# A change to a kernel

A Trainium2 kernel in Tile. Each change is traced through the code before it is run; then its result is given, and at the end why.

## The inputs

From the reference program:

~~~python
D_MODEL = 1024
BATCH = 1
SEQ = 512
DEPTH = 1
A_HEADS = 8
A_LAT = 128
A_HEAD_DIM = 64
IDX_HEADS = 8
IDX_DIM = 64
TOPK_MAX = 256
B_HEADS = 8
B_KV_HEADS = 2
B_HEAD_DIM = 64
WINDOW = 128
BLOCK = 128
N_BUCKETS = 32
MAX_DISTANCE = 128
N_BIAS_HEADS = A_HEADS + B_HEADS
N_GROUPS = 4
EXPERTS_PER_GROUP = 8
N_EXPERTS = N_GROUPS * EXPERTS_PER_GROUP
EXPERT_TOPK = 2
D_EXPERT = 256
ALPHA = (2 * DEPTH) ** 0.25
BETA = (8 * DEPTH) ** -0.25
LN_EPS = 1e-5
RMS_EPS = 1e-6
IN_WIDTHS = (A_HEADS * A_LAT, A_LAT, IDX_HEADS * IDX_DIM, IDX_DIM, IDX_HEADS,
             B_HEADS * B_HEAD_DIM, B_KV_HEADS * B_HEAD_DIM, B_KV_HEADS * B_HEAD_DIM, D_MODEL, D_MODEL)
IN_WIDTH = (A_HEADS * A_LAT + A_LAT + IDX_HEADS * IDX_DIM + IDX_DIM + IDX_HEADS
            + B_HEADS * B_HEAD_DIM + 2 * B_KV_HEADS * B_HEAD_DIM + 2 * D_MODEL)
kernel_name = "hybrid_dsa_swa_sink_hmoe_deepnorm"
_drawn_inputs = setup_inputs
def setup_inputs(seed: int = 0) -> dict:
    key = jax.random.key(seed)
    ks = jax.random.split(key, 20)
    f32 = jnp.float32
    def nrm(k, shape, scale):
        return jax.random.normal(k, shape, f32) * scale
    a_width = A_HEADS * A_HEAD_DIM
    b_width = B_HEADS * B_HEAD_DIM
    return {
        "x": nrm(ks[0], (BATCH, SEQ, D_MODEL), 1.0),
        "w_in": nrm(ks[1], (DEPTH, D_MODEL, IN_WIDTH), D_MODEL ** -0.5),
        "kv_norm_g": 1.0 + nrm(ks[2], (DEPTH, A_LAT), 0.02),
        "w_uv": nrm(ks[3], (DEPTH, A_HEADS, A_LAT, A_HEAD_DIM), A_LAT ** -0.5),
        "w_branch_a": nrm(ks[4], (DEPTH, a_width, D_MODEL), a_width ** -0.5),
        "sinks": nrm(ks[5], (DEPTH, B_HEADS), 0.5),
        "w_branch_b": nrm(ks[6], (DEPTH, b_width, D_MODEL), b_width ** -0.5),
        "w_out": nrm(ks[7], (DEPTH, D_MODEL, D_MODEL), BETA * D_MODEL ** -0.5),
        "rel_bias": nrm(ks[8], (N_BUCKETS, N_BIAS_HEADS), 0.5),
        "ln1_g": 1.0 + nrm(ks[9], (DEPTH, D_MODEL), 0.02),
        "ln1_b": nrm(ks[10], (DEPTH, D_MODEL), 0.02),
        "w_group": nrm(ks[11], (DEPTH, D_MODEL, N_GROUPS), D_MODEL ** -0.5),
        "b_group": nrm(ks[12], (DEPTH, N_GROUPS), 0.01),
        "w_router": nrm(ks[13], (DEPTH, D_MODEL, N_EXPERTS), D_MODEL ** -0.5),
        "b_router": nrm(ks[14], (DEPTH, N_EXPERTS), 0.01),
        "w_gate": nrm(ks[15], (DEPTH, N_EXPERTS, D_MODEL, D_EXPERT), D_MODEL ** -0.5),
        "w_up": nrm(ks[16], (DEPTH, N_EXPERTS, D_MODEL, D_EXPERT), D_MODEL ** -0.5),
        "w_down": nrm(ks[17], (DEPTH, N_EXPERTS, D_EXPERT, D_MODEL), BETA * D_EXPERT ** -0.5),
        "ln2_g": 1.0 + nrm(ks[18], (DEPTH, D_MODEL), 0.02),
        "ln2_b": nrm(ks[19], (DEPTH, D_MODEL), 0.02),
    }
def setup_inputs(seed=0):
    import zlib
    import numpy as np
    out = dict(_drawn_inputs(seed))
    spreads = {}
    factors = {'kv_norm_g': 8.0,
     'sinks': 161.165,
     'b_group': 18.506,
     'b_router': 23.113,
     'ln2_g': 24.559,
     'ln2_b': 24.033,
     'w_branch_b': 3.843}
    for name, (base, spread) in spreads.items():
        noise = np.random.default_rng([zlib.crc32(name.encode()), seed]).standard_normal(out[name].shape)
        drawn = base * np.exp(spread * noise) if base else spread * noise
        out[name] = __import__('jax').numpy.asarray(drawn.astype(out[name].dtype))
    for name, factor in factors.items():
        out[name] = (out[name] * factor).astype(out[name].dtype)
    return out
~~~

## The kernel

This version passes the check below. Parts that the changes do not touch are left out, as marked.

~~~python
import functools
import math
from contextlib import ExitStack
import concourse.bass as bass
import concourse.tile as tile
from concourse import mybir
from concourse.masks import make_identity
from concourse._compat import with_exitstack
F32 = mybir.dt.float32
F32R = mybir.dt.float32r
BF16 = mybir.dt.bfloat16
I32 = mybir.dt.int32
AF = mybir.ActivationFunctionType
ALU = mybir.AluOpType
AX = mybir.AxisListType
PSUM = bass.MemoryType.PSUM
DRAM = bass.MemoryType.DRAM
P = 128
D = 1024
T = 512
NB = 4
KC = 8
NE = 32
CAP = 64
NEG = -float(2.0 ** 100)
GONE = -3.0e38
ALPHA = 2.0 ** 0.25
LN_EPS = 1e-5
RMS_EPS = 1e-6
PAGES = 20
WARM = 14
OV_AT = 8
LOOP_AT = 15
PRE = [3, 6]
WO_PRE = {9: 8, 15: 16}
ORDER = ["k", "i0", "i1", "i2", "i3", "t0", "t1", "t2", "t3", "K", "b0", "g0", "b1", "g1", "b2", "g2", "b3", "g3",
         "q0", "q1", "q2", "q3", "g4", "q4", "g5", "q5", "g6", "q6", "g7", "q7"] + [f"g{i}" for i in range(8, 16)]
TILES = [n for n in ORDER if n[0] != "t"]
SWA_AT = "g3"
DSA_FILL = (1, 1)
@with_exitstack
def block_kernel(ctx: ExitStack, tc: tile.TileContext, xT, x, w_tm, w_in, w_uv, w_br, w_out, relb, oh,
                 kv_g, sinks, ln1_g, ln1_b, ln1_t, w_rt, b_rt, w_up, w_dn, ln2_g, ln2_b, out):
    nc = tc.nc
    const = ctx.enter_context(tc.tile_pool(name="const", bufs=1))
    dram = ctx.enter_context(tc.tile_pool(name="dram", bufs=1, space=DRAM))
    psum = ctx.enter_context(tc.tile_pool(name="psum", bufs=1, space=PSUM))
    small = ctx.enter_context(tc.tile_pool(name="small", bufs=4))
    pages = ctx.enter_context(tc.tile_pool(name="pages", bufs=1))
    def bank(tag, bufs):
        return psum.tile([P, 512], F32, name=tag, tag=tag, bufs=bufs)
    def mm_bank():
        return bank("mm", 2)
    def qk_bank():
        return bank("qk", 2)
    def tr_bank():
        return bank("tr", 2)
    def pv_bank():
        return bank("pv", 2)
    def page(dt, name):
        return pages.tile([P, 2048], dt, name=name, tag="pg", bufs=PAGES)
    def temp(dt, name, tag="ms"):
        return pages.tile([P, 512], dt, name=name, tag=tag, bufs={"ms": 4, "lg": 6, "pt": 6}[tag])
    def bcast(src, n):
        return bass.AP(tensor=src.tensor, offset=src.offset, ap=[[0, P], [1, n]])
    def split(raw, hi, lo):
        nc.scalar.activation(hi, raw, AF.Copy)
        nc.vector.tensor_sub(lo, raw, hi.bitcast(F32))
    def mm3(o, a, b, start, stop):
        nc.tensor.matmul(o, a[0], b[0], start=start, stop=False)
        nc.tensor.matmul(o, a[0], b[1], start=False, stop=False)
        nc.tensor.matmul(o, a[1], b[0], start=False, stop=stop)
    raws, tiles = {}, {}
    at = {"load": 0, "split": 0}
    def w_load_upto(n):
        while at["load"] < min(n, len(TILES) // 2):
            i = at["load"]
            raws[i] = page(F32, "wraw")
            if i == 0:
                nc.sync.dma_start(raws[i][:, 0:1024], w_in[i][:, 0:1024])
            else:
                nc.sync.dma_start(raws[i], w_in[i])
            at["load"] += 1
    def w_split_upto(n):
        while at["split"] < min(n, len(TILES)):
            i = at["split"]
            w_load_upto(i // 2 + 1)
            hl = page(F32R, "whl")
            split(raws[i // 2][:, (i % 2) * 1024:(i % 2 + 1) * 1024], hl[:, 0:1024], hl[:, 1024:2048])
            v = hl.rearrange("p (s k c) -> p s k c", s=2, k=KC)
            tiles[i] = (v[:, 0], v[:, 1])
            at["split"] += 1
# ... lines 93 to 118 left out
    def fill(n):
        for _ in range(n):
            done.add(next(steps, None))
    def need(name):
        while name not in done:
            fill(1)
    iot = const.tile([P, T], F32, name="iot")
    nc.gpsimd.iota(iot, pattern=[[1, T]], base=1, channel_multiplier=0, allow_small_or_imprecise_dtypes=True)
    part1 = const.tile([P, 1], F32, name="part1")
    nc.gpsimd.iota(part1, pattern=[[0, 1]], base=1, channel_multiplier=1, allow_small_or_imprecise_dtypes=True)
    before = const.tile([P, P], BF16, name="before")
    nc.vector.tensor_scalar(before, iot[:, 0:P], part1, None, op0=ALU.is_gt)
    ones = const.tile([P, P], BF16, name="ones")
    nc.vector.memset(ones, 1.0)
    rank4 = const.tile([P, 4], F32, name="rank4")
    nc.vector.tensor_scalar(rank4, iot[:, 0:4], -1.0, 5.0, op0=ALU.mult, op1=ALU.add)
    info = const.tile([P, NB, 16, 5], BF16, name="info")
# ... lines 136 to 138 left out
    ident = const.tile([P, P], F32, name="ident")
    make_identity(nc, ident)
    identr = const.tile([P, P], F32R, name="identr")
    nc.vector.tensor_copy(identr, ident)
    tri = const.tile([P, P], F32, name="tri")
    nc.gpsimd.memset(tri, 0.0)
    nc.gpsimd.affine_select(out=tri, in_=tri, pattern=[[-1, P]], compare_op=ALU.is_ge, fill=NEG, base=0,
                            channel_multiplier=1)
    warm = temp(BF16, "warm")
    nc.vector.memset(warm, 0.0)
    relx = small.tile([33, 16], F32, name="relx", bufs=1)
# ... lines 150 to 152 left out
    dra = dram.tile([8, 640], F32, name="dra")
    drb = dram.tile([8, 384], F32, name="drb")
    ska = dram.tile([8, P, 256], F32, name="ska")
    skb = dram.tile([8, P, 512], F32, name="skb")
# ... lines 157 to 178 left out
    kvg = const.tile([P, P], F32, name="kvg")
    nc.sync.dma_start(kvg, bcast(kv_g, P))
    snk = const.tile([P, 8], F32, name="snk")
    nc.sync.dma_start(snk, bcast(sinks, 8))
    tmraw = page(F32, "tmraw")
    nc.sync.dma_start(tmraw, w_tm)
    pgV = page(F32, "pgV")
    ckv = pgV[:, 0:512].rearrange("p (b c) -> p b c", b=NB)
    vb = pgV[:, 512:1024].rearrange("p (b c) -> p b c", b=NB)
    widx = const.tile([P, NB, 8], F32, name="widx")
    def stack_heads(src_ps, n, scale, h, dst):
        for s in range(2):
            t = dst[(2 * h + s) // 4][:, ((2 * h + s) % 4) * T:((2 * h + s) % 4) * T + n]
            src = src_ps[s * 64:(s + 1) * 64, :n]
            nc.scalar.activation(t[0:64], src, AF.Copy, scale=scale)
            nc.vector.scalar_tensor_tensor(t[64:128], src, scale, t[0:64].bitcast(F32), op0=ALU.mult,
                                           op1=ALU.subtract)
    def stack_keys(src, t, s):
        a, b = (slice(z * 64, (z + 1) * 64) for z in (s, 1 - s))
        nc.scalar.activation(t[a, 0], src, AF.Copy)
        nc.vector.tensor_sub(t[a, 1], src, t[a, 0].bitcast(F32))
        nc.sync.dma_start(t[b].bitcast(F32), t[a].bitcast(F32))
    pgA = page(F32R, "pgA")
    pgB = page(F32R, "pgB")
    kidx = pgA[:, 0:1024].rearrange("p (s t) -> p s t", s=2)
    ckvT = pgB[:, 0:1024].rearrange("p (s t) -> p s t", s=2)
    ckh = pgB[:, 1024:1536].rearrange("p (b c) -> p b c", b=NB)
    ckl = pgB[:, 1536:2048].rearrange("p (b c) -> p b c", b=NB)
    msk = {3: pgA[:, 1024:1536], 2: pgA[:, 1536:1920], 1: const.tile([P, 256], F32R, name="msk1")}
    wT = temp(F32, "wT")
    tmh = page(F32R, "tmh")
    tml = page(F32R, "tml")
    tmhv = tmh.rearrange("p (k c) -> p k c", k=KC)
    tmlv = tml.rearrange("p (k c) -> p k c", k=KC)
    qs = [page(F32R, "qs") for _ in range(2)]
    raw_kv = temp(F32, "rawkv", "lg")
    ms4 = small.tile([P, NB], F32, name="ms4", bufs=1)
    def post_k(_, ps):
        stack_keys(ps[0:64], kidx, 0)
        nc.scalar.activation(wT[64:72], ps[64:72], AF.Copy, scale=8.0 ** -0.5)
    def post_t(b, ps):
        nc.scalar.activation(raw_kv[:, b * P:(b + 1) * P], ps[:, 0:128], AF.Copy)
        nc.scalar.activation(vb[:, b], ps[:, 128:256], AF.Copy)
        sq = small.tile([P, P], F32, name="sq", bufs=1)
        nc.scalar.activation(sq, raw_kv[:, b * P:(b + 1) * P], AF.Square, accum_out=ms4[:, b:b + 1])
    post["k"] = post_k
    post["i"] = lambda i, ps: stack_heads(ps, 384, 1.0, i, qs)
    post["t"] = post_t
    need("k")
    for a, n, h in ((0, 512, 0), (512, 128, 0), (640, 384, 8)):
        pr = qk_bank()
        nc.tensor.matmul(pr[0:8, 0:n], relx[:, h:h + 8], ohp[0:33, a:a + n], start=True, stop=True)
        nc.vector.tensor_copy(rows[0:8, a:a + n], pr[0:8, 0:n])
    nc.gpsimd.dma_start(dra, rows[0:8, 0:640])
    nc.gpsimd.dma_start(drb, rows[0:8, 640:1024])
    need("i0")
    tp = tr_bank()
    for b in range(NB):
        nc.tensor.transpose(tp[:, b * 8:b * 8 + 8], wT[64:72, b * P:(b + 1) * P], ident[64:72, 64:72])
    nc.vector.tensor_copy(widx, tp[:, 0:32].rearrange("p (b h) -> p b h", b=NB))
    pgS = page(F32, "pgS")
    score = {1: pgS[:, 0:256], 2: pgS[:, 256:640], 3: pgS[:, 640:1152]}
    def index_score(b, h):
        n = (b + 1) * P
# ... lines 243 to 247 left out
        nc.tensor.matmul(ps[:, :n], lh, kidx[:, 1, :n], start=False, stop=True)
        rl = temp(F32, "rl")
        nc.scalar.activation(rl[:, :n], ps[:, :n], AF.Relu, scale=0.125)
        if h == 0:
# ... lines 252 to 265 left out
    def topk_steps():
        for b in range(1, NB):
            acc = score[b]
            for r in range(16):
                mx = small.tile([P, 8], F32, name="mx8")
                nc.vector.max(out=mx, in_=acc)
                yield 1
                nc.vector.match_replace(out=acc, in_to_replace=mx, in_values=acc, imm_value=GONE)
                yield 1
            nc.vector.tensor_scalar(msk[b], acc, -2.0e38, NEG, op0=ALU.is_gt, op1=ALU.mult)
            yield 1
    tk = topk_steps()
    def topk(n):
        for _ in range(n):
            next(tk, 0)
    def spread(n, row, cols, sk):
        per = 2048 // n
        t = [page(F32, "bias") for _ in range(8 // per)]
        nc.scalar.dma_start(sk, bass.AP(tensor=row.tensor, offset=row.offset + P - 1,
                                        ap=[[cols, 8], [-1, P], [1, n]]))
        for j, pg in enumerate(t):
            nc.scalar.dma_start(pg.rearrange("p (h n) -> p h n", h=per),
                                sk[j * per:(j + 1) * per].rearrange("h p n -> p h n"))
        return [t[h // per][:, (h % per) * n:(h % per + 1) * n] for h in range(8)]
    tgs = []
    def post_g(i, ps):
        if i % 4 == 0:
            tgs.append(page(F32, "tg"))
        c = (i % 4) * T
        nc.scalar.activation(tgs[i // 4][:, c:c + T], ps, AF.Tanh, scale=0.5)
    kbs = []
    def post_K(_, ps):
        pgK = page(F32R, "pgK")
        for g in range(2):
            t = pgK[:, g * 1024:(g + 1) * 1024].rearrange("p (s t) -> p s t", s=2)
            stack_keys(ps[g * 64:(g + 1) * 64], t, g)
            kbs.append(t)
    qb = []
    def post_b(i, ps):
        if i % 2 == 0:
            qb.append(page(F32R, "qb"))
        stack_heads(ps, T, 0.125, i, qb)
# ... lines 308 to 312 left out
    for b in range(NB):
        nc.vector.scalar_tensor_tensor(ckv[:, b], raw_kv[:, b * P:(b + 1) * P], ms4[:, b:b + 1], kvg, op0=ALU.mult,
                                       op1=ALU.mult)
        topk(2)
    fill(4)
    tp = tr_bank()
    for b in range(NB):
        nc.tensor.transpose(tp[:, b * P:(b + 1) * P], ckv[:, b], ident)
    nc.scalar.activation(ckvT[:, 0], tp, AF.Copy)
    nc.vector.tensor_sub(ckvT[:, 1], tp, ckvT[:, 0].bitcast(F32))
    tb_bias = spread(256, drb, 384, ska)
    while SWA_AT not in done:
        fill(1)
        topk(1)
    ybh = page(F32R, "ybh").rearrange("p (i t) -> p i t", i=4)
    ybl = page(F32R, "ybl").rearrange("p (i t) -> p i t", i=4)
    def swa_logits(b):
        n = P if b == 0 else 2 * P
        per = 512 // n
        m8 = small.tile([P, 8], F32, name="m8")
        Ls = []
        for c in range(8 // per):
            psq = qk_bank()
            L = temp(F32, "Lb", "lg")
            for ii in range(per):
                h = c * per + ii
                o = psq[:, ii * n:(ii + 1) * n]
                lh = qb[h // 4][:, (h % 4) * T + b * P:(h % 4) * T + (b + 1) * P]
                ks = slice((b + 1) * P - n, (b + 1) * P)
                nc.tensor.matmul(o, lh, kbs[h // 4][:, 0, ks], start=True, stop=False)
                nc.tensor.matmul(o, lh, kbs[h // 4][:, 1, ks], start=False, stop=True)
            for ii in range(per):
                h = c * per + ii
                Ls.append(L[:, ii * n:(ii + 1) * n])
                nc.vector.tensor_tensor_reduce(Ls[h], psq[:, ii * n:(ii + 1) * n], tb_bias[h][:, 256 - n:], 1.0,
                                               snk[:, h:h + 1], ALU.add, ALU.max, m8[:, h:h + 1])
            fill(1)
            topk(1)
        return Ls, m8
    def swa_probs(b, Ls, m8):
        s8 = small.tile([P, 8], F32, name="s8a")
        nm = small.tile([P, 8], F32, name="nm")
        nc.vector.tensor_scalar(nm, m8, -1.0, None, op0=ALU.mult)
        se = small.tile([P, 8], F32, name="se")
        nc.vector.tensor_add(se, nm, snk)
        for h in range(8):
            nc.scalar.activation(Ls[h], Ls[h], AF.Exp, bias=nm[:, h:h + 1], accum_out=s8[:, h:h + 1])
        nc.scalar.activation(se, se, AF.Exp)
        nc.vector.tensor_add(s8, s8, se)
        nc.vector.reciprocal(s8, s8)
        for h in range(8):
            nc.scalar.activation(Ls[h], Ls[h], AF.Copy, scale=s8[:, h:h + 1])
    def swa_out(b, Ls):
        n = P if b == 0 else 2 * P
        py = pv_bank()
        parts = [(s, g) for s in range(n // P) for g in range(2)]
        pts = {}
        def turn(s, g):
            tp = tr_bank()
            for i in range(4):
                nc.tensor.transpose(tp[:, i * P:(i + 1) * P], Ls[g * 4 + i][:, s * P:(s + 1) * P], ident)
            pt = temp(F32, "ptb", "pt")
            if g == 0:
                nc.scalar.activation(pt, tp, AF.Copy)
            else:
                nc.vector.tensor_copy(pt, tp)
            pts[s, g] = pt
        turn(*parts[0])
        for x in range(len(parts)):
            if x + 1 < len(parts):
                turn(*parts[x + 1])
            fill(1)
# ... lines 385 to 393 left out
    def post_q(h, o):
        if h % 2 == 0:
            ql[h // 2] = page(F32R, "ql").rearrange("p (h s t) -> p h s t", h=2, s=2)
        t = ql[h // 2][:, h % 2]
        nc.scalar.activation(t[:, 0], o, AF.Copy, scale=sc)
        nc.vector.scalar_tensor_tensor(t[:, 1], o, sc, t[:, 0].bitcast(F32), op0=ALU.mult, op1=ALU.subtract)
    post["q"] = post_q
    lg = {0: swa_logits(0)}
    swa_probs(0, *lg[0])
    for b in range(NB):
        if b + 1 < NB:
            lg[b + 1] = swa_logits(b + 1)
            swa_probs(b + 1, *lg[b + 1])
        fill(1)
        topk(2)
        swa_out(b, lg.pop(b)[0])
    topk(200)
    ta_bias = spread(512, dra, 640, skb)
    yah = page(F32R, "yah").rearrange("p (i t) -> p i t", i=4)
    yal = page(F32R, "yal").rearrange("p (i t) -> p i t", i=4)
    split(ckv, ckh, ckl)
    def dsa_logits(h):
        t = ql[h // 2][:, h % 2]
        La, Lb_, Lc = (temp(F32, "La", "lg") for _ in range(3))
        Ls = {0: La[:, 0:128], 1: La[:, 128:384], 2: Lb_[:, 0:384], 3: Lc}
        m4 = small.tile([P, 4], F32, name="ma4")
        for b in range(NB):
            n = (b + 1) * P
            c0 = P if b == 1 else 0
            if b != 1:
                psq = qk_bank()
            o = psq[:, c0:c0 + n]
            tq = slice(b * P, (b + 1) * P)
            nc.tensor.matmul(o, t[:, 0, tq], ckvT[:, 0, :n], start=True, stop=False)
            nc.tensor.matmul(o, t[:, 0, tq], ckvT[:, 1, :n], start=False, stop=False)
            if b:
                nc.tensor.matmul(o, identr, msk[b], start=False, stop=False)
            nc.tensor.matmul(o, t[:, 1, tq], ckvT[:, 0, :n], start=False, stop=True)
            nc.vector.tensor_tensor_reduce(Ls[b], o, ta_bias[h][:, T - n:], 1.0, -3.0e38, ALU.add, ALU.max,
                                           m4[:, b:b + 1])
            if b:
                fill(DSA_FILL[0])
        s4 = small.tile([P, 4], F32, name="sa4")
        nm = small.tile([P, 4], F32, name="nma")
        nc.vector.tensor_scalar(nm, m4, -1.0, None, op0=ALU.mult)
        for b in range(NB):
            nc.scalar.activation(Ls[b], Ls[b], AF.Exp, bias=nm[:, b:b + 1], accum_out=s4[:, b:b + 1])
        nc.vector.reciprocal(s4, s4)
        for b in range(NB):
            if b < 2:
                nc.vector.tensor_scalar(Ls[b], Ls[b], s4[:, b:b + 1], None, op0=ALU.mult)
            else:
                nc.scalar.activation(Ls[b], Ls[b], AF.Copy, scale=s4[:, b:b + 1])
        return Ls
    wuv = pgV[:, 1024:1536].rearrange("p (h d) -> p h d", h=8)
    nc.scalar.dma_start(wuv, w_uv.rearrange("p (h d) -> p h d", h=8))
    oTs = {}
    def dsa_out(h, Ls):
        po = pv_bank()
        grps = ((0,), (1,), (2, 3))
        pts = {}
        def turn(g):
            tp = tr_bank()
            w = 0
            for s in g:
                for b in range(s, NB):
                    nc.tensor.transpose(tp[:, w:w + P], Ls[b][:, s * P:(s + 1) * P], ident)
                    w += P
            ph, pl = temp(F32R, "ptah", "pt"), temp(F32R, "ptal", "pt")
            nc.scalar.activation(ph[:, :w], tp[:, :w], AF.Copy)
            nc.vector.tensor_sub(pl[:, :w], tp[:, :w], ph[:, :w].bitcast(F32))
            pts[g] = (ph, pl)
        turn(grps[0])
        for x in range(3):
# ... lines 468 to 472 left out
            for s in grps[x]:
                n = (NB - s) * P
                mm3(po[:, s * P:], (ckh[:, s], ckl[:, s]), (ph[:, c:c + n], pl[:, c:c + n]), s == 0, s == 3)
                c += n
        oT = temp(F32, "oT")
        nc.scalar.activation(oT, po, AF.Copy)
        oTs[h] = oT
    def dsa_up(i):
        pu = pv_bank()
        for s in range(2):
            nc.tensor.matmul(pu[s * 64:(s + 1) * 64], wuv[:, 2 * i + s], oTs[2 * i + s], start=True, stop=True)
        nc.scalar.activation(yah[:, i], pu, AF.Copy)
        nc.vector.tensor_sub(yal[:, i], pu, yah[:, i].bitcast(F32))
    need("q0")
    lg = {0: dsa_logits(0)}
    for h in range(8):
        if h + 1 < 8:
            need(f"q{h + 1}")
            lg[h + 1] = dsa_logits(h + 1)
        if h and h % 2 == 0:
            dsa_up(h // 2 - 1)
        dsa_out(h, lg.pop(h))
    fill(2)
    dsa_up(3)
# ... lines 497 to 500 left out
    def br_prep(j):
        if j < 8:
            if j % 2 == 0:
                braws[j // 2] = page(F32, "braw")
                nc.sync.dma_start(braws[j // 2], w_br[j // 2])
            bhl = page(F32R, "bhl")
            split(braws[j // 2][:, (j % 2) * 1024:(j % 2 + 1) * 1024], bhl[:, 0:1024], bhl[:, 1024:2048])
            bhls[j] = bhl.rearrange("p (z s k c) -> p z s k c", z=2, s=2, k=4)
    woraw = {}
    def wo_load(i):
        woraw[i] = page(F32, "woraw")
        nc.sync.dma_start(woraw[i], w_out[i])
    def wo_prep(i):
        hi, lo = page(F32R, "woh"), page(F32R, "wol")
        raw = woraw.pop(i)
        for z in range(2):
            c = slice(z * 1024, (z + 1) * 1024)
            split(raw[:, c], hi[:, c], lo[:, c])
        for k in range(KC):
            wo[i, k] = (hi[:, k * 256:(k + 1) * 256], lo[:, k * 256:(k + 1) * 256])
# ... lines 521 to 525 left out
    def load_pieces(n):
        for e, q in pieces[loaded["n"]:n]:
            t = page(F32, "wexp")
            if q < 2:
                nc.sync.dma_start(t, w_up[e, q])
                ups.setdefault(e, []).append(t)
            else:
                nc.sync.dma_start(t, w_dn[e])
                dns[e] = t
        loaded["n"] = max(n, loaded["n"])
    sel = const.tile([P, NB, NE], BF16, name="sel")
    wts = const.tile([P, NB, NE], F32, name="wts")
    key = const.tile([P, NB, NE], F32, name="key")
    lgt = const.tile([P, NB, 36], F32, name="lgt")
    lgm = const.tile([P, NB, NE], F32, name="lgm")
    tops = const.tile([P, 2, NB], F32, name="tops")
    wrt = const.tile([P, KC, 36], F32, name="wrt")
    nc.sync.dma_start(wrt, w_rt.rearrange("p (k c) -> p k c", k=KC))
    ln1c = const.tile([P, 2, KC], F32, name="ln1c")
    nc.sync.dma_start(ln1c, ln1_t.rearrange("p (z k) -> p z k", z=2))
    cst = const.tile([P, 2, 36], F32, name="cst")
    def route_consts():
        brt = temp(F32, "brt")[:, 0:36]
        nc.sync.dma_start(brt, bcast(b_rt, 36))
        bw = temp(F32, "bw")[:, 0:KC * 36].rearrange("p (k c) -> p k c", k=KC)
        nc.vector.tensor_tensor(bw, wrt, ln1c[:, 1, :, None].to_broadcast([P, KC, 36]), ALU.mult)
        nc.vector.tensor_tensor(wrt, wrt, ln1c[:, 0, :, None].to_broadcast([P, KC, 36]), ALU.mult)
        one = temp(F32, "one")[:, 0:P]
        nc.vector.memset(one, 1.0)
        pc = qk_bank()
        for z, w_ in enumerate((wrt, bw)):
            for k in range(KC):
                nc.tensor.matmul(pc[:, z * 36:(z + 1) * 36], one, w_[:, k], start=(k == 0), stop=(k == KC - 1))
        nc.vector.tensor_copy(cst[:, 0], pc[:, 0:36])
        nc.vector.tensor_add(cst[:, 1], pc[:, 36:72], brt)
# ... lines 561 to 601 left out
    def stats(z, st, q):
        nc.vector.bn_stats(st[:, q], z[:, q * T:(q + 1) * T])
    def deviation(st, eps):
        mv = small.tile([P, 2], F32, name="mv")
        nc.vector.bn_aggr(mv, st)
        rs = small.tile([P, 1], F32, name="rs")
        nc.vector.tensor_scalar(rs, mv[:, 1:2], eps, None, op0=ALU.add)
        nc.scalar.activation(rs, rs, AF.Sqrt)
        nc.vector.reciprocal(rs, rs)
        return mv, rs
    def normalise(z, mv, rs):
        sh = small.tile([P, 1], F32, name="sh")
        nc.vector.scalar_tensor_tensor(sh, mv[:, 0:1], -1.0, rs, op0=ALU.mult, op1=ALU.mult)
        nc.scalar.activation(z, z, AF.Identity, scale=rs, bias=sh)
    def scale_shift(z, mv, rs, g, shared=False):
        for q in range(2):
            c = slice(q * T, (q + 1) * T)
            e = nc.gpsimd if shared and q else nc.vector
            if shared:
                e.tensor_mul(z[:, c], z[:, c], g[:, c])
                e.tensor_add(z[:, c], z[:, c], g[:, D + q * T:D + (q + 1) * T])
            else:
                e.scalar_tensor_tensor(z[:, c], z[:, c], mv[:, 0:1], g[:, c], op0=ALU.subtract, op1=ALU.mult)
                e.scalar_tensor_tensor(z[:, c], z[:, c], rs, g[:, D + q * T:D + (q + 1) * T], op0=ALU.mult,
                                       op1=ALU.add)
    plg = qk_bank()[:, 0:NB * 36].rearrange("p (b c) -> p b c", b=NB)
    xts = {}
    def router_turn(b, q):
        tp = tr_bank()
        for k in range(2):
            c = (q * 2 + k) * P
            nc.tensor.transpose(tp[:, k * P:(k + 1) * P], acc[b][:, c:c + P], ident)
        xt = temp(F32, "x1T")
        nc.scalar.activation(xt[:, 0:256], tp[:, 0:256], AF.Copy)
        xts[b, q] = xt
    def router_part(b, q):
        xt = xts.pop((b, q))
        for k in range(2):
            nc.tensor.matmul(plg[:, b], xt[:, k * P:(k + 1) * P], wrt[:, q * 2 + k],
                             start=(b == 0 and q == 0 and k == 0), stop=(q == 3 and k == 1), skip_group_check=True)
    def route(b, mv, rs):
        r = small.tile([P, 4], F32, name="rr", bufs=2)
        nc.vector.tensor_scalar(r[:, 0:1], mv[:, 0:1], -1.0, None, op0=ALU.mult)
        lg = lgt[:, b]
        nc.vector.scalar_tensor_tensor(lg, cst[:, 0], r[:, 0:1], plg[:, b], op0=ALU.mult, op1=ALU.add)
        nc.vector.scalar_tensor_tensor(lg, lg, rs, cst[:, 1], op0=ALU.mult, op1=ALU.add)
        gm = tops[:, 0, b:b + 1]
        nc.vector.tensor_reduce(gm, lg[:, 0:4], axis=AX.X, op=ALU.max)
        gv = small.tile([P, 4], F32, name="gv", bufs=2)
        nc.vector.scalar_tensor_tensor(gv, lg[:, 0:4], gm, rank4, op0=ALU.is_equal, op1=ALU.mult)
        nc.vector.tensor_reduce(r[:, 1:2], gv, axis=AX.X, op=ALU.max)
        nc.vector.tensor_scalar(gv, gv, r[:, 1:2], NEG, op0=ALU.is_lt, op1=ALU.mult)
        nc.vector.tensor_tensor(lgm[:, b].rearrange("p (g e) -> p g e", g=4),
                                lg[:, 4:36].rearrange("p (g e) -> p g e", g=4),
                                gv[:, :, None].to_broadcast([P, 4, 8]), ALU.add)
        mx = small.tile([P, 16], F32, name="mx16", bufs=2)
# ... lines 658 to 660 left out
        s32 = small.tile([P, NE], F32, name="s32", bufs=2)
# ... lines 662 to 664 left out
    def queue(b):
        pp = qk_bank()
        for bb in range(b):
            nc.tensor.matmul(pp[:, 0:NE], ones, sel[:, bb], start=(bb == 0), stop=False)
        nc.tensor.matmul(pp[:, 0:NE], before, sel[:, b], start=(b == 0), stop=True)
        nc.vector.scalar_tensor_tensor(key[:, b], pp[:, 0:NE], 1.0, sel[:, b], op0=ALU.add, op1=ALU.mult)
    def route_weights():
        eg = small.tile([P, NB, 4], F32, name="eg", bufs=1)
        nc.vector.tensor_tensor(eg, lgt[:, :, 0:4], tops[:, 0, :, None].to_broadcast([P, NB, 4]), ALU.subtract)
        nc.scalar.activation(eg, eg, AF.Exp)
        nc.vector.tensor_tensor(wts, lgm, tops[:, 1, :, None].to_broadcast([P, NB, NE]), ALU.subtract)
        nc.scalar.activation(wts, wts, AF.Exp)
        r = small.tile([P, 2, NB], F32, name="wr", bufs=1)
# ... lines 678 to 681 left out
        nc.vector.reciprocal(r[:, 0], r[:, 0])
        nc.vector.tensor_tensor(wts, wts, r[:, 0, :, None].to_broadcast([P, NB, NE]), ALU.mult)
        wp = small.tile([P, NB, 16], F32, name="wp", bufs=1)
        nc.vector.tensor_add(wp, wts[:, :, 0:16], wts[:, :, 16:32])
# ... lines 686 to 689 left out
    tok = const.tile([P, 16], F32, name="tok")
    wsl = const.tile([P, 16], F32, name="wsl")
    idx = const.tile([P, 16], I32, name="idx")
    def slots(i0, i1):
        pi = qk_bank()
        for i in range(i0, i1):
            G = temp(BF16, "G")[:, 0:T].rearrange("p (b s) -> p b s", b=NB)
            kv = key.rearrange("p b (s e) -> p b s e", s=2)[:, :, :, i:i + 1]
            nc.vector.tensor_tensor(G.rearrange("p b (s c) -> p b s c", s=2),
                                    iot[:, None, None, 0:CAP].to_broadcast([P, NB, 2, CAP]),
                                    kv.to_broadcast([P, NB, 2, CAP]), ALU.is_equal)
            for b in range(NB):
                nc.tensor.matmul(pi[:, i * 8:i * 8 + 5], G[:, b], info[:, b, i], start=(b == 0), stop=(b == NB - 1))
        v = small.tile([P, 16, 8], F32, name="sl", bufs=1)
# ... lines 704 to 710 left out
    x1d = dram.tile([T, D], F32, name="x1d")
    first = {0: [pv_bank(), pv_bank()]}
    def places_of(i, b):
        G = temp(F32, "G1")[:, 0:P]
        kv = key[:, b].rearrange("p (s e) -> p s e", s=2)[:, :, i:i + 1]
        nc.vector.tensor_tensor(G.rearrange("p (s c) -> p s c", s=2), iot[:, None, 0:CAP].to_broadcast([P, 2, CAP]),
                                kv.to_broadcast([P, 2, CAP]), ALU.is_equal)
        return G
    def first_gather(i, b):
        G = places_of(i, b)
        for k in range(KC):
            nc.tensor.matmul(first[i][k // 4][:, (k % 4) * P:(k % 4 + 1) * P], acc[b][:, k * P:(k + 1) * P], G,
                             start=(b == 0 and k % 4 == 0), stop=(b == NB - 1 and k % 4 == 3), skip_group_check=True)
    sts = [small.tile([P, 2, 6], F32, name="st") for _ in range(NB)]
    def normed(b):
        mv, rs = deviation(sts[b], LN_EPS)
        route(b, mv, rs)
        normalise(acc[b], mv, rs)
        scale_shift(acc[b], mv, rs, g1, True)
        nc.gpsimd.dma_start(x1d[b * P:(b + 1) * P], acc[b])
    units = [(q, b) for q in range(2) for b in range(NB)] + [(q, b) for b in range(NB) for q in (2, 3)]
    due = {}
    def later(n, f, *args):
        due.setdefault(n, []).append((f, args))
    for n in range(len(units) + 6):
        if n < len(units):
            q, b = units[n]
            if n in (4, 6):
# ... lines 739 to 757 left out
        for f, args in due.pop(n, ()):
            f(*args)
        if n == len(units) + 2:
            first[1] = [mm_bank(), mm_bank()]
            for b in range(3):
                first_gather(1, b)
    first_gather(1, 3)
    def gather(ix, m=P):
        pg = page(F32, "xg")
        nc.gpsimd.memset(pg[:, 0:D], 0.0)
        nc.gpsimd.indirect_dma_start(out=pg[0:m, 0:D], out_offset=None, in_=x1d[:, :],
                                     in_offset=bass.IndirectOffsetOnAxis(ap=ix, axis=0),
                                     bounds_check=T - 1, oob_is_err=False)
        return pg
    def evac_x(banks, o):
        r = []
        for q in range(2):
            c = o[:, q * T:(q + 1) * T]
            nc.scalar.activation(c, banks[q], AF.Copy)
            r += [c[:, k * P:(k + 1) * P] for k in range(4)]
        return r
    def transposed(pg):
        banks = []
        for q in range(2):
            tp = tr_bank()
            for k in range(4):
                c = (q * 4 + k) * P
                nc.tensor.transpose(tp[:, k * P:(k + 1) * P], pg[:, c:c + P], ident)
            banks.append(tp)
        return evac_x(banks, pg[:, D:2 * D])
    def run(parts, n):
        for _ in range(n):
            if parts:
                parts.pop(0)()
    def up_proj(xt, up, ph=None, parts=()):
        n = len(up)
        m = n * CAP
        ph = ph or mm_bank()
        for k in range(KC):
            for s in range(n):
                nc.tensor.matmul(ph[s * 64:(s + 1) * 64], xt[k][:, s * 64:(s + 1) * 64],
                                 up[s][k // 4][:, (k % 4) * T:(k % 4 + 1) * T], start=(k == 0), stop=(k == KC - 1))
            if k >= 2:
                run(parts, 1)
        h = temp(F32, "h")
        nc.scalar.activation(h[:m, 0:256], ph[:m, 0:256], AF.Silu)
        nc.vector.tensor_mul(h[:m, 0:256], h[:m, 0:256], ph[:m, 256:512])
        return h
    def turn_hidden(h, n, parts=()):
        m = n * CAP
        tp = tr_bank()
        for f in range(2):
            nc.tensor.transpose(tp[:, f * m:(f + 1) * m], h[:m, f * P:(f + 1) * P], ident[:m, :m])
        hT = temp(F32, "hT")
        nc.scalar.activation(hT[:, 0:2 * m], tp[:, 0:2 * m], AF.Copy)
        run(parts, KC)
        return hT
    def down_half(hT, dn, hf):
        m = len(dn) * CAP
        py = pv_bank()
        for f in range(2):
            for s in range(len(dn)):
                c = f * m + s * 64
                nc.tensor.matmul(py[s * 64:(s + 1) * 64], hT[:, c:c + 64],
                                 dn[s][:, f * D + hf * T:f * D + (hf + 1) * T], start=(f == 0), stop=(f == 1))
        return py[:m]
    def down_proj(h, dn, w_, parts=()):
        m = len(dn) * CAP
        hT = turn_hidden(h, len(dn), parts)
        r = []
        for hf in range(2):
            py = down_half(hT, dn, hf)
            yh_, yl_ = temp(F32R, "yh", ("lg", "pt")[hf]), temp(F32R, "yl", ("lg", "pt")[hf])
            nc.scalar.activation(yh_[:m], py, AF.Copy, scale=w_)
            nc.vector.scalar_tensor_tensor(yl_[:m], py, w_, yh_[:m].bitcast(F32), op0=ALU.mult, op1=ALU.subtract)
            r.append((yh_[:m], yl_[:m]))
        return r
    def places(tk_, m):
        ct = temp(F32R, "ct", "pt")
        nc.vector.tensor_scalar(ct[:m], iot[:m], tk_, None, op0=ALU.is_equal)
        return ct[:m]
    def combine(ct, y):
        def part(hf, b):
            pc = qk_bank()
            for z in range(2):
                nc.tensor.matmul(pc, ct[:, b * P:(b + 1) * P], y[hf][z], start=(z == 0), stop=(z == 1))
            a = acc[b][:, hf * T:(hf + 1) * T]
            nc.vector.tensor_add(a, a, pc)
        return [functools.partial(part, hf, b) for hf in range(2) for b in range(NB)]
    cnt = const.tile([P, NE], F32, name="cnt")
    ovt = const.tile([P, NE], F32, name="ovt")
    ovi = const.tile([P, NE], F32, name="ovi")
    ovk = const.tile([P, 4, NB], F32, name="ovk")
    novi = const.tile([P, 1], I32, name="novi")
    jc = const.tile([P, 1], F32, name="jc")
    tv = const.tile([P, NB, 2], F32, name="tv")
    for b in range(NB):
        nc.vector.tensor_scalar(tv[:, b, 0:1], part1, float(b * P), None, op0=ALU.add)
    nc.vector.memset(tv[:, :, 1:2], 1.0)
    nc.vector.memset(jc, 1.0)
    def overflow_tiles():
        pn = mm_bank()
        for b in range(NB):
            nc.tensor.matmul(pn[:, 0:NE], ones, sel[:, b], start=(b == 0), stop=(b == NB - 1))
        nc.vector.tensor_copy(cnt, pn[:, 0:NE])
        nc.vector.tensor_scalar(ovt, cnt, float(CAP), None, op0=ALU.is_gt)
        for m in range(2, T // CAP):
            nc.vector.scalar_tensor_tensor(ovt, cnt, float(m * CAP), ovt, op0=ALU.is_gt, op1=ALU.add)
        with nc.allow_low_precision("small whole numbers"):
            nc.vector.tensor_reduce(novi, ovt, axis=AX.X, op=ALU.add)
        o = small.tile([P, NE], F32, name="ov", bufs=1)
        nc.vector.memset(o, 1.0)
        nc.vector.tensor_tensor_scan(ovi, o, ovt, 0.0, op0=ALU.mult, op1=ALU.add)
        nc.vector.tensor_sub(o, ovi, ovt)
        nc.vector.tensor_scalar(o, o, float(CAP), -float(CAP), op0=ALU.mult, op1=ALU.add)
        g = small.tile([P, NB, NE], F32, name="ovg", bufs=1)
        nc.vector.tensor_tensor(g, key, o[:, None, :].to_broadcast([P, NB, NE]), ALU.add)
        nc.vector.scalar_tensor_tensor(g, key, float(CAP), g, op0=ALU.is_gt, op1=ALU.mult)
        nc.vector.tensor_reduce(ovk[:, 0], g, axis=AX.X, op=ALU.max)
        nc.vector.tensor_reduce(ovk[:, 1], g, axis=AX.X, op=ALU.add)
        nc.vector.tensor_sub(ovk[:, 1], ovk[:, 1], ovk[:, 0])
        w2 = small.tile([P, NB, NE], F32, name="ovw", bufs=1)
        for z in range(2):
            nc.vector.tensor_tensor(w2, g, ovk[:, z, :, None].to_broadcast([P, NB, NE]), ALU.is_equal)
            nc.vector.tensor_mul(w2, w2, wts)
            nc.vector.tensor_reduce(ovk[:, 2 + z], w2, axis=AX.X, op=ALU.add)
    def overflow_tile(j):
        o = small.tile([P, NE], F32, name="ov", bufs=1)
        nc.vector.tensor_scalar(o, ovi, j, None, op0=ALU.is_le)
        ef = small.tile([P, 1], F32, name="ef", bufs=1)
        nc.vector.tensor_reduce(ef, o, axis=AX.X, op=ALU.add)
        ei = small.tile([P, 1], I32, name="ei", bufs=1)
        nc.vector.tensor_scalar(ei, ef, float(NE - 1), None, op0=ALU.min)
        er = nc.values_load(ei[0:1, 0:1], engines=[mybir.EngineType.SP], min_val=0, max_val=NE - 1)
        jt = small.tile([P, 1], F32, name="jt", bufs=1)
        if isinstance(j, float):
            nc.vector.memset(jt, j * CAP)
        else:
            nc.vector.tensor_scalar(jt, j, float(CAP), None, op0=ALU.mult)
        kk = small.tile([P, 2, NB], F32, name="ovkk", bufs=1)
        nc.vector.tensor_scalar(kk, ovk[:, 0:2], jt, None, op0=ALU.subtract)
        og, ow = (temp(F32, "og").rearrange("p (z b c) -> p z b c", z=2, b=NB) for _ in range(2))
        nc.vector.tensor_tensor(og, iot[:, None, None, 0:CAP].to_broadcast([P, 2, NB, CAP]),
                                kk[:, :, :, None].to_broadcast([P, 2, NB, CAP]), ALU.is_equal)
        nc.vector.tensor_tensor(ow, og, ovk[:, 2:4, :, None].to_broadcast([P, 2, NB, CAP]), ALU.mult)
        so = small.tile([P, 3], F32, name="ovs", bufs=1)
        for c, m_ in enumerate((og, ow)):
            po = mm_bank()
            for b in range(NB):
                for z in range(2):
                    nc.tensor.matmul(po[0:CAP, 0:2], m_[:, z, b], tv[:, b], start=(b == 0 and z == 0),
                                     stop=(b == NB - 1 and z == 1))
            nc.vector.tensor_copy(so[0:CAP, c:c + 1], po[0:CAP, c:c + 1])
        nc.vector.tensor_scalar(so[0:CAP, 2:3], so[0:CAP, 0:1], 0.0, 4096.0, op0=ALU.is_equal, op1=ALU.mult)
        io = small.tile([P, 1], I32, name="ovi_", bufs=1)
        nc.vector.scalar_tensor_tensor(io[0:CAP], so[0:CAP, 0:1], -1.0, so[0:CAP, 2:3], op0=ALU.add, op1=ALU.add)
        pg = gather(io[0:CAP, 0:1], CAP)
        up = [page(F32, "wup") for _ in range(2)]
        dn = page(F32, "wdn")
        for q in range(2):
            nc.sync.dma_start(up[q], w_up[bass.ds(er, 1), q].rearrange("o p n -> (o p) n"))
        nc.sync.dma_start(dn, w_dn[bass.ds(er, 1)].rearrange("o p n -> (o p) n"))
        return pg, [up], [dn], so[0:CAP, 0:1], so[0:CAP, 1:2]
    xg0 = page(F32, "xg0")
    xt = {i: evac_x(first[i], xg0[:, i * D:(i + 1) * D]) for i in range(2)}
# ... lines 923 to 927 left out
    def stage(w):
        if w == "ov":
            jobs[w] = overflow_tile(0.0)
        else:
            pg = None
            load_pieces(6 * w + 6)
            if w >= 2:
                pg = gather(idx[:, w:w + 1])
            es = (w, w + 16)
            jobs[w] = (pg, [ups[e] for e in es], [dns[e] for e in es], tok[:, w:w + 1], wsl[:, w:w + 1])
    for w in work[:2]:
        stage(w)
    slots(2, 4)
    stage(work[2])
    late = []
    for n, w in enumerate(work):
        if n % 2 == 0 and 4 + n < 16:
            slots(4 + n, 6 + n)
        if n == 2:
            overflow_tiles()
        if n + 3 < len(work):
            stage(work[n + 3])
        if n + 3 == len(work):
            g2 = page(F32, "ln2")
            nc.sync.dma_start(g2[:, 0:D], bcast(ln2_g, D))
            nc.sync.dma_start(g2[:, D:2 * D], bcast(ln2_b, D))
        if w == LOOP_AT:
            nov = nc.values_load(novi[0:1, 0:1], min_val=0, max_val=15)
            with tc.For_i(1, nov, 1):
                pg, up, dn, tk_, w_ = overflow_tile(jc)
                y = down_proj(up_proj(transposed(pg), up), dn, w_)
                run(combine(places(tk_, CAP), y), 8)
                nc.vector.tensor_scalar(jc, jc, 1.0, None, op0=ALU.add)
        pg, up, dn, tk_, w_ = jobs.pop(w)
        h = up_proj(xt.pop(w), up, None if n else pv_bank(), late)
        if n + 1 < len(work):
            ct = places(tk_, len(up) * CAP)
            if work[n + 1] not in xt:
                xt[work[n + 1]] = transposed(jobs[work[n + 1]][0])
            late = combine(ct, down_proj(h, dn, w_, late))
    run(late, 8)
    zs = page(F32, "zs")
    pz = [qk_bank() for _ in range(2)]
    for b in range(NB):
        G = places_of(15, b)
        for hf in range(2):
            nc.tensor.matmul(pz[hf], G, acc[b][:, hf * T:(hf + 1) * T], start=(b == 0), stop=(b == NB - 1))
    for hf in range(2):
        nc.scalar.activation(zs[:, hf * T:(hf + 1) * T], pz[hf], AF.Copy)
    ins = small.tile([P, 2, NB, 2], F32, name="ins", bufs=1)
    k15 = key.rearrange("p b (s e) -> p b s e", s=2)[:, :, :, 15]
    nc.vector.tensor_scalar(ins[:, 0], k15, float(CAP), None, op0=ALU.is_le)
    nc.vector.scalar_tensor_tensor(ins[:, 0], k15, 0.0, ins[:, 0], op0=ALU.is_gt, op1=ALU.mult)
    nc.vector.tensor_reduce(ins[:, 1, :, 0], ins[:, 0], axis=AX.X, op=ALU.add)
    nc.vector.tensor_scalar(ins[:, 1, :, 1], tv[:, :, 0], -1.0, None, op0=ALU.add)
    idl = small.tile([P, NB], I32, name="idl", bufs=1)
    nc.vector.scalar_tensor_tensor(idl, ins[:, 1, :, 0], 4096.0, ins[:, 1, :, 1], op0=ALU.mult, op1=ALU.add)
    def store(rows, ix):
        nc.gpsimd.indirect_dma_start(out=out[:, :], out_offset=bass.IndirectOffsetOnAxis(ap=ix, axis=0), in_=rows,
                                     in_offset=None, bounds_check=T - 1, oob_is_err=False)
    def finish(z, ix, shared):
        st = small.tile([P, 2, 6], F32, name="st")
        for q in range(2):
            stats(z, st, q)
        mv, rs = deviation(st, LN_EPS / ALPHA ** 2)
        if shared:
            normalise(z, mv, rs)
        scale_shift(z, mv, rs, g2, shared)
        store(z, ix)
    hT = turn_hidden(h, 2)
    for hf in range(2):
        z = zs[:, hf * T:(hf + 1) * T]
        nc.vector.scalar_tensor_tensor(z, down_half(hT, dn, hf), w_, z, op0=ALU.mult, op1=ALU.add)
    for b in range(NB):
        finish(acc[b], idl[:, b:b + 1], True)
    finish(zs[:, 0:D], idx[:, 15:16], False)
def _buckets(dist):
    import numpy as np
    n = np.maximum(dist, 0)
    nf = np.maximum(n, 1).astype(np.float32)
    large = 16 + (np.log(nf / np.float32(16)) / np.float32(math.log(8.0)) * np.float32(16)).astype(np.int32)
    return np.where(n < 16, n, np.minimum(large, 31))
def _layout(i):
    import numpy as np
# ... lines 1012 to 1017 left out
    def cols(a, n):
        return w[:, a:a + n]
    r["w_tm"] = c(np.concatenate([cols(1024, P), cols(2376, P)], 1).reshape(KC, P, 256)
                  .transpose(1, 0, 2)).reshape(P, KC * 256)
    at = {"i": 1152, "b": 1736, "q": 0, "K": 2248}
    def tile_cols(n):
        if n == "k":
            return np.concatenate([cols(1664, 64)] + [cols(1728, 8)] * 8, 1)
        j = int(n[1:] or 0)
        return cols(2504 + j % 2 * D + j // 2 * P, P) if n[0] == "g" else cols(at[n[0]] + j * P, P)
    tl = [tile_cols(n) for n in TILES]
    tl = np.stack(tl).reshape(17, 2, KC, P, P)
# ... lines 1030 to 1052 left out
    r["b_rt"] = c(np.concatenate([i["b_group"][0], i["b_router"][0]]))
    up = np.stack([i["w_gate"][0], i["w_up"][0]], 2).reshape(NE, 2, 4, P, 512)
    r["w_up"] = c(up.transpose(0, 1, 3, 2, 4)).reshape(NE, 2, P, 2048)
    r["w_dn"] = c(i["w_down"][0].reshape(NE, 2, P, D).transpose(0, 2, 1, 3)).reshape(NE, P, 2048)
    return r
_INS = ["xT", "x", "w_tm", "w_in", "w_uv", "w_br", "w_out", "relb", "oh", "kv_g", "sinks", "ln1_g", "ln1_b", "ln1_t",
        "w_rt", "b_rt", "w_up", "w_dn", "ln2_g", "ln2_b"]
def kernel(**inputs):
# ... lines 1061 to 1067 left out
    for name in _INS:
        a = laid[name]
        arrays[f"in_{name}_dram"] = a
        args.append(nc.dram_tensor(f"in_{name}_dram", a.shape, mybir.dt.from_np(a.dtype), kind="ExternalInput").ap())
    args.append(nc.dram_tensor("out_0_dram", (T, D), F32, kind="ExternalOutput").ap())
    with _tile.TileContext(nc) as tc:
        block_kernel(tc, *args)
    r = _run(nc, [arrays], core_ids=[0])
    return r.results[0]["out_0_dram"].reshape(1, T, D)
~~~

## The check

Each version is built for the chip and then run in the instruction-level simulator with its race detector on. The run must end, and the outputs must be finite and agree with the reference within bounds. A version can fail by a data race, a semaphore race, a deadlock, NaN or inf, wrong values, a read of memory that it has not written, or a refusal by the build. The simulator fills memory that was never written with NaN and refuses most reads of bytes that still belong to an earlier tile. Tile gives a tile its slot at its first write; tiles of one tag take their slots in the order in which the code first writes them, while other ready work may be reordered; a deadlock over slots is found when the kernel is built. The race detector takes semaphore waits and drains, with what follows from them, as order. Queue order serves between TensorE's matmuls and transposes, except in the row-tile case below; on another engine it does not order a compute instruction's write after an earlier compute instruction's read, whatever the distance. It also counts as data races, when nothing orders them, two engines on one PSUM bank and 32-partition quadrant, reads included; two matmuls from different row tiles of one tiling mode into one bank and quadrant; and two Pool instructions in which different Q7 cores both read or both write the same 16 partitions, the cores being counted from each operand's start partition. A wait on an engine's compute instruction covers its earlier compute instructions. Most reads of SBUF or PSUM bytes last written under another tensor's name are refused, padding included.

## Change 1, to the kernel above

~~~diff
--- before.py
+++ after.py
@@ -60,7 +60,7 @@
     def page(dt, name):
         return pages.tile([P, 2048], dt, name=name, tag="pg", bufs=PAGES)
     def temp(dt, name, tag="ms"):
-        return pages.tile([P, 512], dt, name=name, tag=tag, bufs={"ms": 4, "lg": 6, "pt": 6}[tag])
+        return pages.tile([P, 512], dt, name=name, tag=tag, bufs={"ms": 4, "pt": 5}[tag])
     def bcast(src, n):
         return bass.AP(tensor=src.tensor, offset=src.offset, ap=[[0, P], [1, n]])
     def split(raw, hi, lo):
@@ -204,14 +204,14 @@
     ckvT = pgB[:, 0:1024].rearrange("p (s t) -> p s t", s=2)
     ckh = pgB[:, 1024:1536].rearrange("p (b c) -> p b c", b=NB)
     ckl = pgB[:, 1536:2048].rearrange("p (b c) -> p b c", b=NB)
-    msk = {3: pgA[:, 1024:1536], 2: pgA[:, 1536:1920], 1: const.tile([P, 256], F32R, name="msk1")}
+    msk = {3: pgA[:, 1024:1536], 2: pgA[:, 1536:1920], 1: pgA[:, 0:256]}
     wT = temp(F32, "wT")
     tmh = page(F32R, "tmh")
     tml = page(F32R, "tml")
     tmhv = tmh.rearrange("p (k c) -> p k c", k=KC)
     tmlv = tml.rearrange("p (k c) -> p k c", k=KC)
     qs = [page(F32R, "qs") for _ in range(2)]
-    raw_kv = temp(F32, "rawkv", "lg")
+    raw_kv = pgV[:, 1536:2048]
     ms4 = small.tile([P, NB], F32, name="ms4", bufs=1)
     def post_k(_, ps):
         stack_keys(ps[0:64], kidx, 0)
@@ -219,7 +219,7 @@
     def post_t(b, ps):
         nc.scalar.activation(raw_kv[:, b * P:(b + 1) * P], ps[:, 0:128], AF.Copy)
         nc.scalar.activation(vb[:, b], ps[:, 128:256], AF.Copy)
-        sq = small.tile([P, P], F32, name="sq", bufs=1)
+        sq = temp(F32, "sq")[:, 0:P]
         nc.scalar.activation(sq, raw_kv[:, b * P:(b + 1) * P], AF.Square, accum_out=ms4[:, b:b + 1])
     post["k"] = post_k
     post["i"] = lambda i, ps: stack_heads(ps, 384, 1.0, i, qs)
@@ -331,9 +331,10 @@
         per = 512 // n
         m8 = small.tile([P, 8], F32, name="m8")
         Ls = []
+        pgL = page(F32, "Lb")
         for c in range(8 // per):
             psq = qk_bank()
-            L = temp(F32, "Lb", "lg")
+            L = pgL[:, c * 512:(c + 1) * 512]
             for ii in range(per):
                 h = c * per + ii
                 o = psq[:, ii * n:(ii + 1) * n]
@@ -414,8 +415,8 @@
     split(ckv, ckh, ckl)
     def dsa_logits(h):
         t = ql[h // 2][:, h % 2]
-        La, Lb_, Lc = (temp(F32, "La", "lg") for _ in range(3))
-        Ls = {0: La[:, 0:128], 1: La[:, 128:384], 2: Lb_[:, 0:384], 3: Lc}
+        pgL = page(F32, "La")
+        Ls = {0: pgL[:, 0:128], 1: pgL[:, 128:384], 2: pgL[:, 512:896], 3: pgL[:, 1024:1536]}
         m4 = small.tile([P, 4], F32, name="ma4")
         for b in range(NB):
             n = (b + 1) * P
@@ -827,7 +828,7 @@
         r = []
         for hf in range(2):
             py = down_half(hT, dn, hf)
-            yh_, yl_ = temp(F32R, "yh", ("lg", "pt")[hf]), temp(F32R, "yl", ("lg", "pt")[hf])
+            yh_, yl_ = temp(F32R, "yh", "pt"), temp(F32R, "yl", "pt")
             nc.scalar.activation(yh_[:m], py, AF.Copy, scale=w_)
             nc.vector.scalar_tensor_tensor(yl_[:m], py, w_, yh_[:m].bitcast(F32), op0=ALU.mult, op1=ALU.subtract)
             r.append((yh_[:m], yl_[:m]))
@@ -870,13 +871,12 @@
         nc.vector.tensor_tensor_scan(ovi, o, ovt, 0.0, op0=ALU.mult, op1=ALU.add)
         nc.vector.tensor_sub(o, ovi, ovt)
         nc.vector.tensor_scalar(o, o, float(CAP), -float(CAP), op0=ALU.mult, op1=ALU.add)
-        g = small.tile([P, NB, NE], F32, name="ovg", bufs=1)
+        g, w2 = (temp(F32, "ovg")[:, 0:NB * NE].rearrange("p (b e) -> p b e", b=NB) for _ in range(2))
         nc.vector.tensor_tensor(g, key, o[:, None, :].to_broadcast([P, NB, NE]), ALU.add)
         nc.vector.scalar_tensor_tensor(g, key, float(CAP), g, op0=ALU.is_gt, op1=ALU.mult)
         nc.vector.tensor_reduce(ovk[:, 0], g, axis=AX.X, op=ALU.max)
         nc.vector.tensor_reduce(ovk[:, 1], g, axis=AX.X, op=ALU.add)
         nc.vector.tensor_sub(ovk[:, 1], ovk[:, 1], ovk[:, 0])
-        w2 = small.tile([P, NB, NE], F32, name="ovw", bufs=1)
         for z in range(2):
             nc.vector.tensor_tensor(w2, g, ovk[:, z, :, None].to_broadcast([P, NB, NE]), ALU.is_equal)
             nc.vector.tensor_mul(w2, w2, wts)
@@ -952,6 +952,7 @@
             nc.sync.dma_start(g2[:, 0:D], bcast(ln2_g, D))
             nc.sync.dma_start(g2[:, D:2 * D], bcast(ln2_b, D))
         if w == LOOP_AT:
+            run(late, 8)
             nov = nc.values_load(novi[0:1, 0:1], min_val=0, max_val=15)
             with tc.For_i(1, nov, 1):
                 pg, up, dn, tk_, w_ = overflow_tile(jc)
@@ -961,10 +962,10 @@
         pg, up, dn, tk_, w_ = jobs.pop(w)
         h = up_proj(xt.pop(w), up, None if n else pv_bank(), late)
         if n + 1 < len(work):
-            ct = places(tk_, len(up) * CAP)
             if work[n + 1] not in xt:
                 xt[work[n + 1]] = transposed(jobs[work[n + 1]][0])
-            late = combine(ct, down_proj(h, dn, w_, late))
+            y = down_proj(h, dn, w_, late)
+            late = combine(places(tk_, len(up) * CAP), y)
     run(late, 8)
     zs = page(F32, "zs")
     pz = [qk_bank() for _ in range(2)]
~~~

### Trace

1. Hunks in order.
- `temp`: tag "lg" (6 slots) is removed, and "pt" goes from 6 to 5 slots.
- `msk[1]` moves from a const tile to `pgA[:, 0:256]`, overlapping `kidx[:, 0]`.
- `raw_kv` moves to `pgV[:, 1536:2048]`.
- `sq` becomes an "ms" temp.
- `swa_logits`: one "pg" page per call holds the logits.
- `dsa_logits`: one "pg" page per call holds `Ls`.
- `down_proj`: all four of `yh_`, `yl_` use "pt".
- `overflow_tiles`: `g` and `w2` become two "ms" temps.
- `run(late, 8)` is added before the `For_i` at `w == LOOP_AT`.
- `places` moves after `down_proj`, so `ct` ("pt") is written after `y`.

2. Leftover "lg" use. The printed uses are `rawkv`, `Lb`, `La` and `yh`/`yl`, and the diff edits all four. No printed call passes "lg" afterwards. SBUF use shrinks by 7 × 2 KiB plus the small tiles.

3. `msk[1]` over `kidx`. `kidx = pgA[:, 0:1024]`, so columns 0:256 are the high half of the keys for tokens 0..255. The overwrite is `tensor_scalar(msk[1], acc, ...)`, which comes after 32 yields of `topk_steps` for b=1.
- Is an `index_score` traced after that write? Its call sites (lines 252 to 265) are left out.
- They lie above `def topk_steps`. The printed `topk` calls start at the `ckv` loop (`topk(2)` four times, 8 steps), so step 33 falls in the `while SWA_AT not in done` loop or later.
- The `post` entries printed are k, i, t, and none of them calls `index_score`.
- Both accesses are to the same tile `pgA`, so Tile draws the write-after-read edge from the matmul reads and from the `stack_keys` DMA.
- The dtype is F32R, as before, and the shape [128, 256] matches `o` for b=1, where n=256.
On the printed lines the overwrite follows the last read.

4. `raw_kv` in `pgV`. `ckv` takes 0:512, `vb` 512:1024, `wuv` 1024:1536 and `raw_kv` 1536:2048, so the four are disjoint. `post_t` writes block b before `Square` and the `ckv` loop read it, all under the name `pgV`. The first write of `pgV` is still in `post_t(0)`.

5. `sq` on "ms" (4 slots). It is written once and never read, so it is released after its own activation. Other "ms" tiles near it are `warm`, `wT` (last read by the transposes after `need("i0")`) and the `rl` tiles. `rows` and `ohp` come from left-out lines, and their printed reads end before `need("i0")`. The "t" steps come after i3 in ORDER, so none of these holds a slot against `sq`.

6. SWA page. For b=0, n=128 and per=4, so c=0,1 write columns 0:1024, and `turn` reads s=0 only. For b≥1, n=256 and per=2, so c=0..3 write all 2048 columns. Two calls are live at once (`lg[b]` and `lg[b+1]`), which adds two "pg" slots.
- Named pages live then: `pgV`, `pgA`, `pgB`, `pgS`, the bias page (per=8, 1 page), `pgK`, `qb` ×2, `ybh`, `ybl`, `tg` 1–2, `ql` up to a few, `pgL` ×2.
- That is 13 to 17 of 20, plus the x and weight stream pages.
The total cannot be formed from the printed lines.

7. DSA page. `Ls` occupies 0:128, 128:384, 512:896 and 1024:1536, with widths 128, 256, 384, 512 = (b+1)·128. Each is fully written by `tensor_tensor_reduce` before it is read. The gaps are never read.
- Live pages: `pgV`, `pgA`, `pgB`, bias ×2 (per=4), `ybh`, `ybl`, `yah`, `yal`, `tg` up to 4, `ql` up to 4, `pgL` ×2. That is up to 19 before stream pages.
- By then `ql[0]` is freed after head 1 and `tg[3]` appears only at g12, so the peak is lower, about 17.
This is tight against `PAGES = 20`. The stream lookahead that decides it is left out.

8. "pt" with 5 slots in `swa_out` and `dsa_out`. `swa_out` holds 2 at a time.
- `dsa_out` writes ph0, pl0 and then, by the pattern of `pts`, the next group one ahead: ph1, pl1.
- ph2 takes the fifth slot, and pl2 needs the slot of pl0 or ph0.
- Lines 468–472 are left out. With a lookahead of one, `mm3` of group 0 is traced before `turn(grps[2])` and needs only ph0 and pl0, so the slot frees.
- The next head's ph0 needs a slot freed by `mm3` of group 0 or 1 of the previous head, traced earlier.

9. "pt" in the expert loop. Each trip now writes yh0, yl0, yh1, yl1, ct, which is exactly 5 tiles, all read by the 8 `combine` parts kept in `late`. Can the next trip's yh0 be traced before those parts?
- Trip n+1: `up_proj(..., late)` runs one part for each k=2..7, which is 6 parts.
- `down_proj(h, dn, w_, late)` calls `turn_hidden`, whose `run(parts, KC)` runs the last 2 parts.
- Only after that comes `temp(F32R, "yh", "pt")`.
All readers of the old five tiles precede the new writes, and the parts need only "qk" banks and `acc`.
- Trip 0: `late` is empty, and the earlier "pt" tiles belong to SWA and DSA.
- The "ov" job has m=64 and writes and reads `[:m]` only.
- Last trip: `up_proj` runs 6 parts, and `run(late, 8)` runs the rest.
With `places` left before `down_proj`, a sixth tile would have been live, and the moved line removes that case.

10. The dynamic loop. The body writes yh0, yl0, yh1, yl1 and then `places(tk_, CAP)`, so it needs all 5 slots. `run(late, 8)` before the loop empties `late` in place, so the previous expert's five tiles have no reader after the loop. The following `up_proj` and `down_proj` get an empty list, and each part still runs exactly once. The added parts use `qk_bank` matmuls and a vector add on `acc`, with data edges to the body's adds.

11. `g` and `w2` on "ms". Both are live together, which takes 2 of 4 slots. Is a long-lived "ms" tile held at n=2?
- The `G` tiles of `slots(6, 8)` are read by matmuls traced before this point.
- `h` and `hT` of trip 1 are consumed by then, and `late` holds only "pt" tiles.
- `g` is fully written (128 columns as [4, 32]) before the reduces, and `w2` is written before `tensor_mul`.
- Everything runs on VectorE with SBUF operands starting at partition 0.
- A later `h`, `hT`, `og` or `ow` that takes a slot of `g` or `w2` waits for that slot on these vector reads.

12. Weighing. No printed line shows a certain fault. The possible faults, in the order they would be met, are a "pg" slot deadlock from the two extra pages (steps 6 and 7, decided by left-out stream code) and wrong values if an index score were traced after `msk[1]` is written. The riskiest new access that can be traced is the "pt" reuse at exactly 5 slots. It is closed by `run(parts, KC)` in `turn_hidden` and by `run(late, 8)` before the loop. The forecast is a pass, with the page count as the open risk.

Verdict before the run: it passes the check (chance of passing: 62 in 100).

### Result

The version passed the check.

## Why change 1 passed

A near version deadlocked:

~~~text
DeadlockException: Deadlock detected!
Tile yh_5827 (needed by I-5724, BassTileLoopBlock from kernel.py::956) is waiting for a slot of tag 'pt' of pool 'pages' (bufs=5); all of that tag's slots are held by ct_5708, yh_5695, yh_5704, yl_5696, yl_5705.
If the tiles on a line above must be live at the same time, raise bufs= for their tag or give some of them another tag.
  line 1073, in kernel: with _tile.TileContext(nc) as tc:
~~~

From that version to this one:

~~~diff
--- before.py
+++ after.py
@@ -28,5 +28,5 @@
 LN_EPS = 1e-5
 RMS_EPS = 1e-6
-PAGES = 22
+PAGES = 20
 WARM = 14
 OV_AT = 8
@@ -953,4 +953,5 @@
             nc.sync.dma_start(g2[:, D:2 * D], bcast(ln2_b, D))
         if w == LOOP_AT:
+            run(late, 8)
             nov = nc.values_load(novi[0:1, 0:1], min_val=0, max_val=15)
             with tc.For_i(1, nov, 1):
~~~

The tightest place is tag "pt". It now has 5 slots, and each expert trip but the last writes five tiles: two `yh_`, two `yl_` and `ct`. Their readers are the 8 `combine` parts deferred in `late`.

The deciding rule comes from the code and the message: a slot returns only after the tile's last reader, so readers that would otherwise depend on the block, as these parts do through the "qk" banks and `acc`, must be traced before a block that needs the slot.

On ordinary trips `up_proj` runs 6 parts (k=2..7), and `run(parts, KC)` in `turn_hidden` runs the last 2 before the next `yh_` is written. At `w == LOOP_AT` the `For_i` body comes before `up_proj` and needs five "pt" tiles itself. The added `run(late, 8)` retires the old five first.

The near version lacks that line; its other difference, `PAGES = 22`, sizes tag "pg", not "pt". The loop block I-5724 waits for a slot for yh_5827 while ct_5708, yh_5695, yh_5704, yl_5696 and yl_5705 hold all five. Their numbers run in the order yh, yl, yh, yl, ct that one trip writes, and only the previous trip's tiles still have parts in `late`, which without that line are run after the loop. That build gave no program, so nothing reached a chip.

In the original kernel half of the `yh_`/`yl_` went to "lg". Each tag had 6 slots, so the old and new tiles fitted together: 3+3 on "pt" and 2+2 on "lg".

The trace in hindsight. The forecast was right, and step 10 decided it. False steps:
- Step 3: "entries printed are k, i, t". `post["q"] = post_q` is printed too.
- Step 9: "a sixth tile would have been live". After 6 parts both hf=0 tiles are free, so 4 are live, later 5 (not run).
- Step 9: "Last trip: `up_proj` runs 6 parts". The tail (`places_of(15, b)`) marks that trip as `LOOP_AT`, so it runs 0.
- Step 10: "following ... `down_proj`". None follows on that trip.
- Step 9: "Each trip now writes" five tiles. The last trip skips the `if n + 1 < len(work)` branch and writes none outside the `For_i` body.

Steps 3, 5, 6, 7 and 8 rested on left-out lines, and "about 17" was a guess. The pass settles that 20 pages suffice and that, in the simulator, the `msk[1]` overwrite spoils no index score.

To carry over. When a tag is cut to exactly the tiles one trip keeps live and their readers are deferred, check at every place that writes that tag, a `For_i` body included, that the deferred readers are traced first. Count which tiles the remaining deferred parts still read, in the order of the list.
